# A change to a kernel

A Trainium2 kernel in raw Bass. Each change is traced through the code before it is run; then its result is given, and at the end why.

## The inputs

From the reference program:

~~~python
D_MODEL = 1024
BATCH = 1
SEQ = 1024
DEPTH = 2
GRID_W = 64
CTX_LEN = 256
N_EVEN = (DEPTH + 1) // 2
N_ODD = DEPTH // 2
D_FF = -(-(8 * D_MODEL) // (3 * 256)) * 256
NORM_EPS = 1e-6
D_HY = D_MODEL // 2
HY_ORDER = 2
HY_SHORT = 3
HY_EMB = 33
HY_BANDS = (HY_EMB - 1) // 2
HY_FILTER_ORDER = 64
HY_FAST_DECAY = 0.3
HY_SLOW_DECAY = 1.5
HY_TARGET = 1e-2
MLA_HEADS = 8
MLA_NOPE = 64
MLA_ROPE = 32
MLA_V = 64
MLA_Q_RANK = 384
MLA_KV_RANK = 256
MLA_SCALE = (MLA_NOPE + MLA_ROPE) ** -0.5
ROPE_AXIS = MLA_ROPE // 2
ROPE_BASE = 10000.0
Q_BLOCK = 128
EVEN_IN = (HY_ORDER + 1) * D_HY + MLA_Q_RANK + MLA_KV_RANK + MLA_ROPE
EVEN_MIX = D_HY + MLA_HEADS * MLA_V
D_RNN = 1280
RG_BLOCKS = 10
RG_BW = D_RNN // RG_BLOCKS
RG_CONV = 4
RG_C = 8.0
kernel_name = 'hybrid_hyena_mla_rglru_flow_block'
~~~

The reference program's inputs, by name, type and shape:

~~~text
x: float32 [1, 1024, 1024]
c: float32 [1, 1024]
ctx: float32 [1, 256, 1024]
c_ctx: float32 [1024]
ada_w: float32 [2, 1024, 6144]
ada_b: float32 [2, 6144]
norm1_g: float32 [2, 1024]
norm2_g: float32 [2, 1024]
ffn_w_in: float32 [2, 1024, 5632]
ffn_w_out: float32 [2, 2816, 1024]
ev_w_in: float32 [1, 1024, 2208]
hy_short_w: float32 [1, 3, 1536]
hy_short_b: float32 [1, 1536]
hy_w1: float32 [1, 33, 64]
hy_b1: float32 [1, 64]
hy_w2: float32 [1, 64, 64]
hy_b2: float32 [1, 64]
hy_w3: float32 [1, 64, 1024]
hy_freq: float32 [1, 64]
hy_bias: float32 [1, 2, 512]
mla_q_norm_g: float32 [1, 384]
mla_w_uq: float32 [1, 384, 768]
mla_kv_norm_g: float32 [1, 256]
mla_w_ukv: float32 [1, 256, 1024]
mla_qk_g_q: float32 [1, 96]
mla_qk_g_k: float32 [1, 96]
ev_w_out: float32 [1, 1024, 1024]
rg_w_in: float32 [1, 1024, 2560]
rg_conv_w: float32 [1, 4, 1280]
rg_conv_b: float32 [1, 1280]
rg_w_a: float32 [1, 2, 10, 128, 128]
rg_b_a: float32 [1, 2, 1280]
rg_w_x: float32 [1, 2, 10, 128, 128]
rg_b_x: float32 [1, 2, 1280]
rg_lambda: float32 [1, 2, 1280]
rg_w_out: float32 [1, 1280, 1024]
~~~

## The kernel

This version passes the check below. Parts that the changes do not touch are left out, as marked.

~~~python
import math
from contextlib import ExitStack, contextmanager
import numpy as np
import concourse.bass as bass
from concourse import mybir
F32 = mybir.dt.float32
F32R = mybir.dt.float32r
ACT = mybir.ActivationFunctionType
ALU = mybir.AluOpType
AX_X = mybir.AxisListType.X
P = 128
D = 1024
KT = D // P
LAT, CTX = 1024, 256
T = LAT + CTX
# ... lines 16 to 19 left out
HG = 2
GROUPS = HT // HG
# ... lines 22 to 24 left out
NOPE, VD, HEADS = 64, 64, 8
QD = NOPE + ROPE
# ... lines 27 to 29 left out
RT = D_RNN // P
HID_F = 64
EMB = 33
GRID_W = 64
BANK = 512
CHUNKS = {T: [(0, 512), (512, 512), (1024, 256)], LAT: [(0, 512), (512, 512)]}
# ... lines 36 to 50 left out
BASE = 16512
# ... lines 52 to 57 left out
H0 = X0 + KT * T
R0 = H0 + 2 * KT * T
END = (229368 - BASE) // 32 * 8
ATT0 = END - 4 * T
# ... lines 62 to 69 left out
assert _at <= SS0
# ... lines 71 to 78 left out
for _p in PHASES:
    _p.w0, _p.a0, _p.last = _w, _a, _p is PHASES[-1]
# ... lines 81 to 84 left out
class Steps:
    def __init__(self, eng, sem):
        self.eng, self.sem, self.n, self.extra = eng, sem, 0, 0
# ... lines 88 to 94 left out
    @contextmanager
    def loop(self, count, per):
        before = self.n
        with self.eng.Fori(0, count) as i:
            self.extra = i * per
            yield i
        assert self.n == before + per, (self.n - before, per)
        self.extra, self.n = 0, before + count * per
class Kernel:
    def __init__(self, nc, ctx, dram):
        self.nc, self.ctx, self.d, self.placed = nc, ctx, dram, {}
        self.bank = ctx.enter_context(nc.psum_tensor("bank", [P, 8, BANK], F32))
        self.acc = [self.bank[:, 3 * s:3 * s + 3, :].rearrange("p b n -> p (b n)") for s in range(2)]
        self.w = [self.at(f"w_raw{s}", W0 + s * WS, [P, WS]) for s in range(2)]
        self.w_hi = [self.at(f"w_hi{s}", S0 + 2 * s * WS, [P, WS], F32R) for s in range(2)]
        self.w_lo = [self.at(f"w_lo{s}", S0 + (2 * s + 1) * WS, [P, WS], F32R) for s in range(2)]
        self.x = self.at("x", X0, [P, KT, T])
        self.h_hi = self.at("h_hi", H0, [P, KT, T], F32R)
        self.h_lo = self.at("h_lo", H0 + KT * T, [P, KT, T], F32R)
        self.ss = self.at("ss", SS0, [P, T])
        self.c = c = {name: self.at("c_" + name, at, [P, n]) for name, (at, n) in CONSTS.items()}
        self.ident, self.ones, self.mods, self.coef = c["ident"], c["ones"], c["mods"], c["coef"]
        self.gains, self.ada_b, self.cc, self.silu_c = c["gains"], c["ada_b"], c["cc"], c["silu_c"]
        self.hy_w, self.hy_b, self.mlp = c["hy_w"], c["hy_b"], c["mlp"]
        self.g_lat, self.stat, self.rstd = c["g_lat"], c["stat"], c["rstd"]
        self.rg_w, self.rg_b, self.rg_ba = c["rg_w"], c["rg_b"], c["rg_ba"]
        self.rg_lam, self.rg_sp = c["rg_lam"], c["rg_sp"]
        self.w_full = [self.sem(f"weights_landed{s}") for s in range(2)]
        self.split_hi = [self.sem(f"weights_hi{s}") for s in range(2)]
        self.split_lo = [self.sem(f"weights_lo{s}") for s in range(2)]
        self.half_done, self.hi_ready, self.h_mid = self.sem("half_done"), self.sem("hi_ready"), self.sem("h_mid")
        self.acc_full = [self.sem(f"sums_ready{s}") for s in range(2)]
        self.acc_free = [self.sem(f"sums_read{s}") for s in range(2)]
        self.stat_full, self.ms_ready, self.sd_ready = self.sem("stat_full"), self.sem("ms_ready"), self.sem("sd_ready")
        self.rstd_ready, self.bc_full, self.rr_ready = self.sem("rstd_ready"), self.sem("bc_full"), self.sem("rr_ready")
        self.xr_ready, self.h_ready = self.sem("xr_ready"), self.sem("h_ready")
# ... lines 131 to 137 left out
        assert X0 + 9664 + NT * ROPE <= H0
        self.hy_z = self.at("h_z", R0, [P, CT, T])
        self.hy_gate = self.at("h_gate", H0, [P, CT, T])
        self.hy_spec = self.at("h_spec", H0 + 5120, [P, 14, D_HY])
        self.hy_tf = self.at("h_tf", H0 + 12288, [P, TAB])
        self.hy_landed, self.hy_spec_in, self.hy_gate_in = self.sem("y_landed"), self.sem("y_spec_in"), self.sem("y_gate_in")
        self.m_landed, self.m_folded = self.sem("m_landed"), self.sem("m_folded")
    def at(self, name, word, shape, dt=F32):
        key = (word, tuple(shape), str(dt))
        if key not in self.placed:
            self.placed[key] = self.nc.alloc_sbuf_tensor_at(name, shape, dt, offset=BASE + 4 * word)
        return self.placed[key]
    def sem(self, name):
        return self.ctx.enter_context(self.nc.semaphore(name))
# ... lines 152 to 154 left out
def load_next(k, e, p):
    for s in range(2):
        e.wait_ge(k.split_lo[s], p + 1)
        e.dma_start(k.w[s][:, :], k.d["weights"][p + 1, s]).then_inc(k.w_full[s], 16)
def load_weights(k, e, ph):
    with e.Fori(0, ph.pairs - 1 if ph.last else ph.pairs) as i:
        load_next(k, e, i + ph.w0)
def full(use):
    return use + 2
def split_hi(k, e, s, pair, sem, count):
    e.wait_ge(k.w_full[s], pair * 16 + 16)
    e.wait_ge(sem, count)
    e.activation(k.w_hi[s][:, :], k.w[s][:, :], ACT.Copy).then_inc(k.split_hi[s], 1)
def split_lo(k, e, s, pair):
    e.wait_ge(k.split_hi[s], pair + 1)
    e.tensor_tensor(k.w_lo[s][:, :], k.w[s][:, :], k.w_hi[s][:, :].bitcast(F32), ALU.subtract
                    ).then_inc(k.split_lo[s], 1)
def product(k, e, s, out, kt, rhs, tokens, at=0, stride=P, first=True, last=True, ready=None, base=0):
    for kk in range(kt):
        if ready:
            e.wait_ge(ready, base + kk + 1)
        hi, lo = rhs(kk)
        c1 = at + kk * stride
        passes = ((k.w_hi[s], hi), (k.w_hi[s], lo), (k.w_lo[s], hi))
        for n, (w, x) in enumerate(passes):
            for c, m in CHUNKS[tokens]:
# ... lines 181 to 186 stand in the diff
        e.wait_ge(k.split_lo[s], pair + 1)
        e.wait_ge(k.acc_free[s], use + 1)
    for kk, s in FIRST_ORDER:
        if s == 0:
            e.wait_ge(ready, base + kk + 1)
        hi, lo = rhs(kk)
        c1 = kk * P
        passes = ((k.w_hi[s], hi), (k.w_hi[s], lo), (k.w_lo[s], hi))
        for n, (w, x) in enumerate(passes):
            for c, m in CHUNKS[tokens[s]]:
                mm = e.matmul(k.acc[s][:, c:c + m], w[:, c1:c1 + P], x[:, c:c + m],
                              start=(kk == 0 and n == 0), stop=(kk == KT - 1 and n == 2))
        if kk == KT - 1:
            mm.then_inc(k.acc_full[s], 1)
def item(k, e, s, pair, use, rhs, tokens, ready=None, base=0):
    e.wait_ge(k.split_lo[s], pair + 1)
    e.wait_ge(k.acc_free[s], use + 1)
    product(k, e, s, k.acc[s], KT, rhs, tokens, ready=ready, base=base).then_inc(k.acc_full[s], 1)
NORM_TILES = [NT, NT, NT, LAT // P]
class Norm:
    def __init__(self, k, n):
        self.n, self.tiles = n, NORM_TILES[n]
        self.tokens = self.tiles * P
        self.chunks = CHUNKS[self.tokens]
        self.rr = k.at(f"rr{n}", R0 + T, [P, T])
        self.xr = k.at(f"xr{n}", R0 + 2 * T, [P, 2, T])
        self.bcs = sum(len(CHUNKS[t * P]) for t in NORM_TILES[:n])
        self.h_base = n * KT
    def tensor(self, k, e):
        if k.sqs:
            e.wait_ge(k.ss_done, k.sqs)
        for j in range(self.tiles):
            mm = e.matmul(k.bank[:, 6, j:j + 1], k.ss[:, j * P:(j + 1) * P], k.ones[:, 0:1], start=True, stop=True)
        mm.then_inc(k.stat_full, 1)
        e.wait_ge(k.rstd_ready, self.n + 1)
        for c, (c0, n) in enumerate(self.chunks):
            if c == 2:
                e.wait_ge(k.rr_ready, self.bcs + 1)
            for j in range(c0 // P, (c0 + n) // P):
                at = j * P - c0
                mm = e.matmul(k.bank[:, 7 - c % 2, at:at + P], k.rstd[:, j:j + 1].to_broadcast([P, P]), k.ident[:, :],
                              start=True, stop=True)
            mm.then_inc(k.bc_full, 1)
    def vector(self, k, e):
# ... lines 231 to 236 left out
        def low(kk):
            e.wait_ge(k.hi_ready, self.h_base + kk + 1)
            e.tensor_tensor(k.h_lo[:, kk, 0:self.tokens], self.xr[:, kk % 2, 0:self.tokens],
                            k.h_hi[:, kk, 0:self.tokens].bitcast(F32), ALU.subtract).then_inc(k.h_ready, 1)
        for kk in range(KT):
            if kk >= 2:
                low(kk - 2)
                e.wait_ge(k.h_ready, self.h_base + kk - 1)
            e.tensor_tensor(self.xr[:, kk % 2, 0:self.tokens], k.x[:, kk, 0:self.tokens], self.rr[:, 0:self.tokens],
                            ALU.mult).then_inc(k.xr_ready, 1)
        low(KT - 2)
        low(KT - 1)
    def scalar(self, k, e):
# ... lines 250 to 252 left out
        for c, (c0, m) in enumerate(self.chunks):
            e.wait_ge(k.bc_full, self.bcs + c + 1)
            e.activation(self.rr[:, c0:c0 + m], k.bank[:, 7 - c % 2, 0:m], ACT.Copy).then_inc(k.rr_ready, 1)
        for kk in range(KT):
            e.wait_ge(k.xr_ready, self.h_base + kk + 1)
            for who, (c0, c1) in enumerate(((0, LAT), (LAT, T))[:1 + (self.tokens > LAT)]):
                at = (n * 2 + who) * 2 * KT + kk
                half = self.xr[:, kk % 2, c0:c1]
                ins = e.activation(half, half, ACT.Identity, scale=k.coef_a(n, who, kk), bias=k.coef_b(n, who, kk))
            ins.then_inc(k.h_mid, 1)
            e.wait_ge(k.h_mid, self.h_base + kk + 1)
            e.activation(k.h_hi[:, kk, 0:self.tokens], self.xr[:, kk % 2, 0:self.tokens], ACT.Copy
# ... lines 265 to 267 left out
class Stream:
    def __init__(self, k):
        words = KT * ADA_M * P
        assert H0 + 30080 + ADA_M * P <= END - words and words <= 4 * WS
        self.w = [k.at(f"ada_w{s}", at, [P, KT, ADA_M * P]) for s, at in enumerate((S0, END - words))]
        self.full = [k.sem(f"ada_landed{s}") for s in range(2)]
        self.sums = [k.sem(f"ada_sums{s}") for s in range(2)]
        self.read = [k.sem(f"ada_read{s}") for s in range(2)]
        self.stored = [k.sem(f"ada_stored{s}") for s in range(2)]
        self.columns = [k.sem(f"ada_columns{s}") for s in range(2)]
        self.row = [k.at(f"ada_row{s}", H0 + 28544 + s * ADA_M * P, [P, ADA_M * P]) for s in range(2)]
# ... lines 279 to 281 left out
        self.made = self.copied = 0
    def load(self, k, e):
        for s in range(2):
            e.dma_start(self.w[s][:, :, :], k.d["ada_w"][s]).then_inc(self.full[s], 16)
        with e.Fori(0, ADA_LOADS // 2 - 1) as i:
            for s in range(2):
                e.wait_ge(self.sums[s], i + 1)
                e.dma_start(self.w[s][:, :, :], k.d["ada_w"][i * 2 + (s + 2)]).then_inc(self.full[s], 16)
    def products(self, k, e, count):
        with e.Fori(0, count) as n:
            i = n + self.made
            for s in range(2):
                e.wait_ge(self.full[s], i * 16 + 16)
                e.wait_ge(self.stored[s], i + 1)
                for half in range(2):
                    for j in range(4):
                        kk = 4 * half + j
                        mm = e.matmul(self.group[s][j], k.silu_c[:, 32 * kk:32 * kk + 32], self.w[s][:, kk, :],
                                      start=(half == 0), stop=(half == 1))
                mm.then_inc(self.sums[s], 1)
# ... lines 302 to 307 left out
        self.made += count
    def copy(self, k, e, count):
        with e.Fori(0, count) as n:
            i = n + self.copied
# ... lines 312 to 318 left out
        self.copied += count
# ... lines 320 to 335 left out
    def add(o, a, b, lag=0):
# ... lines 337 to 396 left out
def prologue(k):
# ... lines 398 to 430 left out
    before = [sum(npos[p] for p, _ in jobs[:j]) for j in range(5)]
    with nc.Block() as block:
# ... lines 433 to 454 left out
        def _(e):
            for s in range(2):
                e.sem_inc(k.acc_free[s], 1)
                e.sem_inc(k.acc_full[s], 1)
            e.wait_ge(landed, 64)
            for c, n in CHUNKS[T]:
                mm = e.matmul(k.acc[0][0:HID_F, c:c + n], w12[0:EMB, 0:HID_F], zin[0:EMB, c:c + n], start=True, stop=True)
            mm.then_inc(mm_full, 1)
# ... lines 463 to 465 left out
            for c, n in CHUNKS[T]:
                mm = e.matmul(k.acc[0][0:HID_F, c:c + n], w12[0:HID_F, HID_F:2 * HID_F], tmp[0:HID_F, c:c + n],
                              start=True, stop=True)
            mm.then_inc(mm_full, 1)
# ... lines 470 to 495 left out
        def _(e):
# ... lines 497 to 505 left out
            def reduce_angle(sums, n):
                rows = slice(0, HID_F)
# ... lines 508 to 514 left out
                e.tensor_scalar(arg[rows, :], arg[rows, :], PI, -PI, ALU.min, ALU.max).then_inc(arg_ready, 1)
# ... lines 516 to 518 left out
            for order in range(2):
# ... lines 520 to 536 left out
                e.sem_inc(xh_ready, 1)
                e.wait_ge(spec_full, before[j + 1])
                butterfly_ctx(e, steps, hw[:, M_LAT:NT], xh)
                e.sem_inc(xh_ready, 1)
# ... lines 541 to 578 left out
        def _(e):
            e.memset(k.silu_c[:, :], 0.0).then_inc(padded, 1)
            for s in range(2):
                e.sem_inc(ada.stored[s], 1)
# ... lines 583 to 589 left out
def even_in(k):
# ... lines 591 to 598 left out
    HP = 6
    taps = k.hy_w[:, :].rearrange("p (m t) -> p m t", t=3)
    with nc.Block() as block:
# ... lines 602 to 612 left out
        def _(e):
# ... lines 614 to 616 left out
            def centres(i, s):
                e.wait_ge(k.acc_full[s], full(i + a0))
# ... lines 619 to 625 left out
            for j in range(LT + 1):
                s, pair = j % 2, HP + j // 2
                if pair + 1 < ph.pairs:
                    split_hi(k, e, s, w0 + pair + 1, k.acc_full[s], full(a0 + pair))
                e.wait_ge(k.acc_full[s], full(a0 + pair))
                if j < LT:
                    e.activation(lat[:, j, :], k.acc[s][:, 0:T], ACT.Copy).then_inc(k.acc_free[s], 1)
                else:
                    e.activation(rope[0:ROPE, :], k.acc[s][0:ROPE, 0:T], ACT.Copy).then_inc(k.acc_free[s], 1)
        @block.vector
        def _(e):
# ... lines 637 to 640 left out
            with steps.loop(HP, 6) as i:
                for s in range(2):
# ... lines 643 to 645 left out
                    for a, b in ((0, LAT), (LAT, T)):
                        for tap, lo, hi, sh in ((0, a + 1, b, -1), (2, a, b - 1, 1)):
# ... lines 648 to 653 left out
                            else:
                                ins.then_inc(k.acc_free[s], 1)
                    e.wait_ge(k.acc_free[s], i + (a0 + 2))
                    e.sem_inc(done, 1)
# ... lines 658 to 662 left out
        def _(e):
            e.sem_inc(uc_free, 2)
            e.wait_ge(k.xr_ready, norm.h_base + KT)
            latent_inputs(k, e)
            with e.Fori(0, HP) as i:
                for s in range(2):
# ... lines 669 to 671 left out
                    e.sem_inc(uc_free, 1)
# ... lines 673 to 681 left out
    for kk in range(3):
        e.tensor_scalar(k.wq[:, kk, :], k.wq[:, kk, :], k.g_lat[:, kk:kk + 1], None, ALU.mult).then_inc(k.m_folded, 1)
    for kk in range(2):
        e.tensor_scalar(k.wkv[:, kk, :], k.wkv[:, kk, :], k.g_lat[:, 3 + kk:4 + kk], None, ALU.mult).then_inc(k.m_folded, 1)
def latents(k):
# ... lines 687 to 695 left out
    at = R0 + 8000
# ... lines 697 to 718 left out
    tokens = lambda a, t: a[0:QD, :, t * P:(t + 1) * P].rearrange("p (b h) c -> p b h c", b=2)
    with nc.Block() as block:
# ... lines 721 to 725 left out
        def _(e):
            def products(t):
# ... lines 728 to 742 left out
                for kk in range(LT):
                    c = 384 if kk < 3 else 386
                    mm = e.matmul(k.bank[:, 4 * s, c:c + 1], sqc[:, s, kk, :], k.ones[:, 0:1],
                                  start=kk in (0, 3), stop=kk in (2, 4))
                mm.then_inc(sums, 1)
            def turn(t):
# ... lines 749 to 751 left out
                for h in range(HEADS):
                    mm = e.transpose(k.bank[0:QD, 4 * s + h // 4, (h % 4) * P:(h % 4 + 1) * P], qb[:, s, h, :], k.ident[:, :])
                mm.then_inc(trq_full, 1)
                for h in range(HEADS):
                    mm = e.transpose(k.bank[0:QD, 4 * s + 2 + h // 4, (h % 4) * P:(h % 4 + 1) * P], kb[:, s, h, :],
                                     k.ident[:, :])
                mm.then_inc(trk_full, 1)
# ... lines 759 to 765 left out
        def _(e):
# ... lines 767 to 770 left out
            def queries_out(t):
                e.wait_ge(trq_full, t + 1)
                e.activation(tokens(qT, t), turned(t % 2, 0), ACT.Copy).then_inc(q_out, 1)
# ... lines 774 to 793 left out
        def _(e):
            steps = Steps(e, steps_sem)
            def keys_out(t):
                e.wait_ge(trk_full, t + 1)
                e.tensor_copy(tokens(kT, t), turned(t % 2, 1)).then_inc(k_out, 1)
# ... lines 799 to 844 left out
def attention(k):
# ... lines 846 to 851 left out
    acc = k.at("a_psum", R0 + 5120, [P, 2, 2, BANK])
# ... lines 853 to 857 left out
    DEPTH = 7
# ... lines 859 to 901 left out
    with nc.Block() as block:
# ... lines 903 to 912 left out
        def _(e):
            def high(h):
# ... lines 915 to 936 left out
        def _(e):
            def scores(h, j):
# ... lines 939 to 944 left out
                for c, m in CHUNKS[T] if j < 8 else [(LAT, CTX)]:
                    out = c if j < 8 else 0
                    mm = e.matmul(score_sums(h, j)[:, out:out + m], q, k_hi[h % 2][0:QD, c:c + m], start=True, stop=True)
                mm.then_inc(s_full, 1)
# ... lines 949 to 952 left out
            def spread(h, p):
                e.wait_ge(mx_done, h * NT + 2 * p + 2 if h or p == 4 else 8)
                out = free_slot(row_slot[h, p])
                for n in range(2):
                    j = 2 * p + n
                    mm = e.matmul(out[:, n * P:(n + 1) * P], mx[:, h % 2, j:j + 1].to_broadcast([P, P]), ident_r[:, :],
                                  start=True, stop=True)
                mm.then_inc(slot_full, 1)
            def transposed(u):
# ... lines 962 to 968 left out
                for i, (a, b) in enumerate(passes):
                    mm = e.matmul(out[:, 0:m], a[n][0:QD + 1, kt * P:(kt + 1) * P], b[n][0:QD + 1, q0:q0 + m],
                                  start=(i == 0), stop=(i == 2))
                mm.then_inc(slot_full, 1)
            def values(h, kt):
                if kt == 0 and h >= 2:
                    e.wait_ge(att_done, 2 * (h - 1))
                for c in range(2):
                    u = h * UNITS + 2 * kt + c
                    e.wait_ge(slot_read, unit_slot[u] + 1)
                    mm = e.matmul(k.bank[64 * c:64 * c + 64, 6 + h % 2, :], v[:, kt, h * VD:(h + 1) * VD], pT[:, u % DEPTH, :],
                                  start=(kt == 0), stop=(kt == NT - 1))
                mm.then_inc(pv_done, 1)
            def context(h):
# ... lines 983 to 985 left out
                for n in range(2):
                    probs = pT[:, (u + n) % DEPTH, 0:CTX]
                    e.matmul(out[0:64, 0:CTX], v[:, 8 + n, h * VD:(h + 1) * VD], probs, start=(n == 0), stop=(n == 1))
                    mm = e.matmul(out[64:128, 0:CTX], k.ones[:, 0:64], probs, start=(n == 0), stop=(n == 1))
                mm.then_inc(slot_full, 1)
            def row_sums(h):
                e.wait_ge(sum_done, (h + 1) * ADDS)
                out = free_slot(sum_slot[h])
                for c in range(2):
                    mm = e.matmul(out[64 * c:64 * c + 64, :], k.ones[:, 0:64], acc[:, h % 2, c, :], start=True, stop=True)
                mm.then_inc(slot_full, 1)
# ... lines 997 to 1022 left out
        def _(e):
            def maximum(h, j):
                e.wait_ge(s_full, h * NT + j + 1)
                e.reduce_max(mx[:, h % 2, j:j + 1], score_sums(h, j)[:, 0:T if j < 8 else CTX], AX_X).then_inc(mx_done, 1)
# ... lines 1027 to 1038 left out
            def scale(h, c):
                e.wait_ge(ri_ready, 2 * h + 2)
                e.wait_ge(pv_done, (h + 1) * NT)
                rows = slice(64 * c, 64 * c + 64)
                e.tensor_tensor(attT[64 * (h % 2):64 * (h % 2) + 64, h // 2, c * BANK:(c + 1) * BANK],
                                k.bank[rows, 6 + h % 2, :], rs[rows, :], ALU.mult).then_inc(att_done, 1)
# ... lines 1045 to 1095 left out
        def _(e):
# ... lines 1097 to 1112 left out
            def context(h):
# ... lines 1114 to 1117 left out
                e.activation(ctx_raw[:, :], k.bank[:, slot_bank(slot), 0:CTX], ACT.Copy).then_inc(slot_read, 1)
# ... lines 1119 to 1131 left out
def hyena(k):
    nc, d = k.nc, k.d
    CH = D_HY // 2
    z, gate, spec, tf = k.hy_z, k.hy_gate, k.hy_spec, k.hy_tf
# ... lines 1136 to 1163 left out
    with nc.Block() as block:
# ... lines 1165 to 1177 left out
        def _(e):
            e.wait_ge(landed, 32)
            for pair in pairs:
# ... lines 1181 to 1199 left out
                for j, part, order, h in pair:
# ... lines 1201 to 1203 left out
                    for c in range(2):
# ... lines 1205 to 1207 left out
                        for pos, r in enumerate(resid[part]):
                            o = yo[part][r]
                            mm = inverse(e, ti, ys[h], r, pos, c, out[:, o:o + (P if r in (0, 6) else 2 * P)])
                        mm.then_inc(yr_full, 1)
        @block.scalar
        def _(e):
            for pair in pairs:
                for j, part, order, h in pair:
# ... lines 1216 to 1219 left out
                for j, part, order, h in pair:
# ... lines 1221 to 1224 left out
        def _(e):
# ... lines 1226 to 1247 left out
            def back_lat(yr, cv, i_tmp):
                y = lambda r, im=0, n=P: yr[:, :, YO_LAT[r] + im * P:YO_LAT[r] + im * P + n]
                buf = lambda n, w=P: i_tmp[:, n * 256:n * 256 + 2 * w].rearrange("p (c t) -> p c t", c=2)
                ps, qw = buf(0, 2 * P), buf(2, 2 * P)
                u, v = [buf(4 + n) for n in range(3)], [buf(7 + n) for n in range(3)]
                ev, od, od2 = [buf(10), buf(11)], [buf(12), buf(13)], [spare[:, n] for n in range(2)]
# ... lines 1254 to 1298 left out
            for pair in pairs:
                for j, part, order, h in pair:
# ... lines 1301 to 1305 left out
                    e.sem_inc(xh_ready, 1)
                e.wait_ge(spec_in, 16 * (j // 2 + 1))
                for j, part, order, h in pair:
                    products(j, part, h)
                for j, part, order, h in pair:
# ... lines 1311 to 1315 left out
                    e.tensor_tensor(z[:, 2 * h:2 * h + 2, t0:t0 + n], cv[h][:, :, 0:n],
                                    gate[:, 2 * h:2 * h + 2, t0:t0 + n], ALU.mult).then_inc(z_ready, 1)
                    e.wait_ge(z_ready, j + 1)
        @block.gpsimd
        def _(e):
            for j, (part, order, h) in enumerate(jobs):
# ... lines 1322 to 1326 left out
def gate_rows(k, layer, part):
    gates = k.mods[:, 96 * layer:96 * layer + 96].rearrange("p (m w) -> p m w", w=2)
    return gates[:, 8 * part:8 * part + 8, :]
def add_branch(k, e, s, m, gate, old, tokens):
    for n, (a, b) in enumerate(((0, LAT), (LAT, T))[:1 + (tokens > LAT)]):
        ins = e.scalar_tensor_tensor(out=k.x[:, m, a:b], in0=k.acc[s][:, a:b], scalar=gate(m, n),
                                     in1=old[:, m, a:b], op0=ALU.mult, op1=ALU.add)
    ins.then_inc(k.acc_free[s], 1)
def square_tile(k, e, s, m, use, base, sq, tokens):
    e.wait_ge(k.acc_free[s], use + 2)
    e.wait_ge(k.ss_done, base + m - 1)
    e.activation(sq[:, s, 0:tokens], k.x[:, m, 0:tokens], ACT.Square).then_inc(k.sq_ready, 1)
def sum_squares(k, e, cleared, base, sq, tokens):
    e.memset(k.ss[:, 0:tokens], 0.0).then_inc(cleared, 1)
    e.wait_ge(cleared, 1)
    for m in range(KT - 1):
        e.wait_ge(k.sq_ready, base + m + 1)
        e.tensor_tensor(k.ss[:, 0:tokens], k.ss[:, 0:tokens], sq[:, m % 2, 0:tokens], ALU.add).then_inc(k.ss_done, 1)
        e.wait_ge(k.ss_done, base + m + 1)
def last_square(k, e, base, sq, tokens):
    e.wait_ge(k.sq_ready, base + KT)
    e.wait_ge(k.ss_done, base + KT - 1)
    e.tensor_tensor(k.ss[:, 0:tokens], k.ss[:, 0:tokens], sq[:, (KT - 1) % 2, 0:tokens], ALU.add).then_inc(k.ss_done, 1)
def even_out(k):
# ... lines 1351 to 1354 left out
    z = k.at("h_z", R0, [P, CT, T])
    attT = k.at("attT", ATT0, [P, 4, T])
    sq = k.at("sq_ev", R0 + CT * T, [P, 2, T])
    source = lambda kk: z[:, kk, :] if kk < CT else attT[:, kk - CT, :]
    rows = gate_rows(k, 0, 2)
    with nc.Block() as block:
# ... lines 1361 to 1366 left out
        def _(e):
            with e.Fori(0, ph.pairs) as i:
                for s in range(2):
                    item(k, e, s, i + w0, i + a0, k.rhs_h, T, ready=z_ready, base=0)
        @block.scalar
        def _(e):
            split_hi(k, e, 0, w0, k.acc_full[0], a0 + 1)
            for kk in range(KT):
                e.activation(k.h_hi[:, kk, :], source(kk), ACT.Copy).then_inc(z_hi, 1)
            with e.Fori(0, ph.pairs) as i:
                for s in range(2):
                    split_hi(k, e, 1 - s, i + (w0 + s), k.acc_full[1 - s], i + (a0 + 1 + s))
                    square_tile(k, e, s, i * 2 + s, i + a0, base, sq, T)
        @block.vector
        def _(e):
            split_lo(k, e, 0, w0)
            for kk in range(KT):
                e.wait_ge(z_hi, kk + 1)
                e.tensor_tensor(k.h_lo[:, kk, :], source(kk), k.h_hi[:, kk, :].bitcast(F32), ALU.subtract
                                ).then_inc(z_ready, 1)
            e.wait_ge(x_in, 16)
            with e.Fori(0, ph.pairs) as i:
                for s in range(2):
                    split_lo(k, e, 1 - s, i + (w0 + s))
                    e.wait_ge(k.acc_full[s], full(i + a0))
                    add_branch(k, e, s, i * 2 + s, lambda m, n: rows[:, m, n:n + 1], k.x, T)
            last_square(k, e, base, sq, T)
        @block.gpsimd
        def _(e):
            sum_squares(k, e, cleared, base, sq, T)
    k.sqs += KT
def ffn(k, layer):
    nc, d, ph = k.nc, k.d, PH[f"ffn{layer}"]
    w0, a0, last = ph.w0, ph.a0, ph.last
    base = k.sqs
    tokens = T if layer == 0 else LAT
    norm = Norm(k, 2 * layer + 1)
    hid_hi = [k.at(f"hid_hi{n}", R0 + 2 * n * HG * T, [P, HG, T], F32R) for n in range(2)]
    hid_lo = [k.at(f"hid_lo{n}", R0 + (2 * n + 1) * HG * T, [P, HG, T], F32R) for n in range(2)]
    sg = k.at("silu_gate", R0 + 4 * HG * T, [P, T])
# ... lines 1407 to 1413 stand in the diff
    in_at = lambda g: (g * 3 + (w0 - 1), g * 6 + (a0 - 4))
    out_at = lambda g: (g * 3 + (w0 + 4), g * 6 + (a0 + 4))
    end = GROUPS - 1
    end_at = (w0 + 3 * end + 2, a0 + 6 * end + 2)
    def schedule(e, take_in, take_out):
        take_in(0, 0, (w0, a0), True)
        with e.Fori(0, end // 2) as b:
            for n in range(2):
                g = b * 2 + n
                take_in(g + 1, (n + 1) % 2, in_at(g + 1))
                take_out(g, n, out_at(g), False)
        take_out(end, 0, end_at, True)
    with nc.Block() as block:
        @block.sync
        def _(e):
            load_weights(k, e, ph)
        @block.tensor
        def _(e):
            norm.tensor(k, e)
            def take_in(g, buf, at, first=False):
                for t in range(HG):
                    if first and t == 0:
# ... lines 1436 to 1442 stand in the diff
                for m in range(KT):
                    s = m % 2
# ... lines 1445 to 1452 stand in the diff
            split_hi(k, e, 1, w0, k.acc_full[1], a0 + 1)
            norm.scalar(k, e)
            def take_in(g, buf, at, first=False):
                for t in range(HG):
                    early = first and t == 0
                    if early:
                        split_hi(k, e, 0, at[0] + (t + 1), k.acc_full[0], full(at[1] + t))
                    else:
# ... lines 1461 to 1466 stand in the diff
                    e.wait_ge(hid_ready, g * HG + (t + 1))
                    e.activation(hid_hi[buf][:, t, 0:tokens], hid[:, 0:tokens], ACT.Copy).then_inc(hi_done, 1)
            def take_out(g, buf, at, ends):
                split_hi(k, e, 1, at[0], k.acc_full[1], at[1] + 1)
                for m in range(KT):
                    s, use = m % 2, at[1] + m // 2
                    if m == half and not (ends and last):
                        split_hi(k, e, 0, at[0] + 1, k.acc_full[1], full(at[1] + (half // 2 - 1)))
                    if ends and not last:
                        square_tile(k, e, s, m, use, base, sq, tokens)
                    if ends and last:
                        e.wait_ge(k.acc_free[s], use + 2)
                        e.dma_start(d["out"][:, m, :], k.x[:, m, 0:LAT]).then_inc(stored, 16)
                if ends and last:
                    e.wait_ge(stored, 16 * KT)
            schedule(e, take_in, take_out)
        @block.vector
        def _(e):
            split_lo(k, e, 1, w0)
            norm.vector(k, e)
            e.sem_inc(lo_done, 1)
            def take_in(g, buf, at, first=False):
# ... lines 1489 to 1497 stand in the diff
                    e.wait_ge(hid_ready, g * HG + (t + 1))
                    e.sem_inc(k.acc_free[1], 1)
                    e.wait_ge(hi_done, g * HG + (t + 1))
                    e.tensor_tensor(hid_lo[buf][:, t, 0:tokens], hid[:, 0:tokens],
                                    hid_hi[buf][:, t, 0:tokens].bitcast(F32), ALU.subtract).then_inc(lo_done, 1)
            def take_out(g, buf, at, ends):
                for s in range(2):
                    e.wait_ge(k.acc_free[s], at[1] + 1)
                split_lo(k, e, 1, at[0])
                for m in range(KT):
# ... lines 1508 to 1513 stand in the diff
            schedule(e, take_in, take_out)
        if not last:
            @block.gpsimd
            def _(e):
                e.wait_ge(k.stat_full, norm.n + 1)
                sum_squares(k, e, cleared, base, sq, tokens)
    if not last:
        k.sqs += KT
def rg_lru(k):
    nc, d, ph = k.nc, k.d, PH["rg_in"]
    w0, a0 = ph.w0, ph.a0
    norm = Norm(k, 2)
    y = k.at("y", X0, [P, RT, LAT])
    a = k.at("rg_a", R0, [P, 2, T])
    th = k.at("rg_th", R0 + 2 * T, [P, 2, T])
    rg = k.at("rg_g", R0 + 4 * T, [P, 4, T])
    xc = k.at("rg_xc", R0 + 8 * T, [P, T])
    gw = k.at("rg_gw", R0 + 9 * T, [P, 4, P])
    gw_hi = k.at("rg_gw_hi", R0 + 9 * T + 4 * P, [P, 4, P], F32R)
    gw_lo = k.at("rg_gw_lo", R0 + 9 * T + 8 * P, [P, 4, P], F32R)
    assert 9 * T + 12 * P <= END - R0
    xc_hi, xc_lo = k.at("rg_xc_hi", R0 + 7 * T, [P, T], F32R), k.at("rg_xc_lo", SS0, [P, T], F32R)
# ... lines 1536 to 1544 left out
    with nc.Block() as block:
# ... lines 1546 to 1556 left out
        def _(e):
            norm.tensor(k, e)
            def gate_products(i):
                e.wait_ge(gw_lo_done, i + 1)
                e.wait_ge(xc_hi_done, i + 1)
                for g in range(4):
                    s = g % 2
                    e.wait_ge(k.acc_free[s], i * 3 + (a0 + 2 + g // 2))
                    for p, (w, x) in enumerate(((gw_hi, xc_hi), (gw_lo, xc_hi), (gw_hi, xc_lo))):
                        if p == 2 and g == 0:
                            e.wait_ge(xc_lo_done, i + 1)
                        for c, n in CHUNKS[T]:
                            mm = e.matmul(k.acc[s][:, c:c + n], w[:, g, :], x[:, c:c + n], start=(p == 0), stop=(p == 2))
                    mm.then_inc(k.acc_full[s], 1)
            first_pair(k, e, w0, a0, k.rhs_h, (T, LAT), k.h_ready, norm.h_base)
            gate_products(0)
            with e.Fori(0, RT - 1) as b:
                item(k, e, 0, b + (w0 + 1), b * 3 + (a0 + 3), k.rhs_h, T)
                item(k, e, 1, b + (w0 + 1), b * 3 + (a0 + 3), k.rhs_h, LAT)
                gate_products(b + 1)
        @block.scalar
        def _(e):
            split_hi(k, e, 1, w0, k.acc_full[1], a0 + 1)
            norm.scalar(k, e)
            e.wait_ge(kept, 16)
            e.sem_inc(y_done, 1)
            e.sem_inc(mixed, 1)
            def branches(i):
                e.wait_ge(k.acc_full[0], full(i * 3 + a0))
                e.activation(xc[:, :], k.acc[0][:, 0:T], ACT.Identity, scale=taps[:, i, 2:3],
                             bias=k.rg_b[:, bass.ds(i, 1)]).then_inc(centre, 1)
                split_hi(k, e, 0, i + (w0 + 1), k.acc_full[0], full(i * 3 + a0))
                e.wait_ge(gw_in, i * 16 + 16)
                e.wait_ge(k.acc_full[1], i * 3 + (a0 + 1))
# ... lines 1591 to 1593 left out
                e.wait_ge(k.acc_full[1], full(i * 3 + a0))
                e.activation(y[:, i, :], k.acc[1][:, 0:LAT], ACT.Gelu_apprx_tanh).then_inc(k.acc_free[1], 1)
            def gates(i, more):
                e.wait_ge(mixed, i + 1)
                for g in range(4):
                    s = g % 2
                    e.wait_ge(k.acc_full[s], full(i * 3 + (a0 + 1 + g // 2)))
                    e.activation(rg[:, g, :], k.acc[s][:, 0:T], ACT.Sigmoid, bias=bias[:, i, g:g + 1]
                                 ).then_inc(k.acc_free[s], 1)
                for s in range(2):
                    e.wait_ge(k.acc_free[s], i * 3 + (a0 + 4))
                e.sem_inc(sig, 1)
# ... lines 1606 to 1612 left out
                if more:
                    split_hi(k, e, 1, i + (w0 + 1), k.acc_full[1], i * 3 + (a0 + 4))
# ... lines 1615 to 1625 left out
        def _(e):
            steps = Steps(e, steps_sem)
            split_lo(k, e, 1, w0)
            norm.vector(k, e)
            def convolution(i):
                e.wait_ge(centre, i + 1)
                n = 0
                for tap, sh in ((0, -2), (1, -1), (3, 1)):
                    for lo0, hi0 in ((0, LAT), (LAT, T)):
                        lo, hi = lo0 + max(0, -sh), hi0 - max(0, sh)
                        ins = e.scalar_tensor_tensor(out=xc[:, lo:hi], in0=k.acc[0][:, lo + sh:hi + sh],
# ... lines 1637 to 1641 left out
                        else:
                            ins.then_inc(k.acc_free[0], 1)
                steps.settle()
                e.wait_ge(k.acc_free[0], i * 3 + (a0 + 2))
                e.sem_inc(conv, 1)
            def block_of(i, more):
# ... lines 1648 to 1650 left out
                e.sem_inc(gated, 1)
# ... lines 1652 to 1655 left out
                if more:
                    split_lo(k, e, 1, i + (w0 + 1))
# ... lines 1658 to 1660 left out
                e.sem_inc(mixed, 1)
                if more:
                    convolution(i + 1)
                    halves(i + 1)
                    split_lo(k, e, 0, i + (w0 + 2))
# ... lines 1666 to 1671 left out
                e.sem_inc(y_done, 1)
# ... lines 1673 to 1679 left out
            split_lo(k, e, 0, w0 + 1)
# ... lines 1681 to 1683 left out
def rg_out(k):
# ... lines 1685 to 1689 left out
    y_hi = k.at("y_hi", H0, [P, RT, LAT], F32R)
    y_lo = k.at("y_lo", H0 + RT * LAT, [P, RT, LAT], F32R)
    x_old = k.at("x_old", R0, [P, KT, LAT])
    sq = k.at("sq_rg", R0 + KT * LAT, [P, 2, LAT])
    rows = gate_rows(k, 1, 2)
    half = RT // 2
    with nc.Block() as block:
# ... lines 1697 to 1702 left out
        def _(e):
            with e.Fori(0, KT // 2) as i:
                for s in range(2):
                    for h in range(2):
                        e.wait_ge(k.split_lo[h], i * 2 + (w0 + s + 1))
                        if h == 0:
                            e.wait_ge(k.acc_free[s], i + (a0 + 1))
                        rhs = lambda kk: (y_hi[:, h * half + kk, :], y_lo[:, h * half + kk, :])
                        product(k, e, h, k.acc[s], half, rhs, LAT, first=(h == 0), last=(h == 1), ready=y_ready,
                                base=h * half).then_inc(k.acc_full[s] if h else k.half_done, 1)
# ... lines 1713 to 1722 left out
        def _(e):
# ... lines 1724 to 1729 left out
            with e.Fori(0, KT // 2) as i:
                for s in range(2):
                    split_lo(k, e, 1, i * 2 + (w0 + s))
                    split_lo(k, e, 0, i * 2 + (w0 + s + 1))
                    e.wait_ge(k.acc_full[s], full(i + a0))
# ... lines 1735 to 1770 left out
def _filter_constants():
    zs, wins = [], []
    for length, n in ((LAT, N_LAT), (CTX, N_CTX)):
        kk = np.arange(length, dtype=np.float32)
# ... lines 1775 to 1778 left out
        half = length // 2
# ... lines 1780 to 1796 left out
def _tiles(w, m=P):
    kk, mm = w.shape
# ... lines 1799 to 1871 left out
~~~

## The check

Each version is built for the chip and then run in the instruction-level simulator with its race detector on. The run must end, and the outputs must be finite and agree with the reference within bounds. A version can fail by a data race, a semaphore race, a deadlock, NaN or inf, wrong values, a read of memory that it has not written, or a refusal by the build. The simulator fills memory that was never written with NaN and refuses most reads of bytes that still belong to an earlier tile.

## Change 1, to the kernel above

~~~diff
--- before.py
+++ after.py
@@ -181,6 +181,22 @@
                 mm = e.matmul(out[:, c:c + m], w[:, c1:c1 + P], x[:, c:c + m],
                               start=(first and kk == 0 and n == 0), stop=(last and kk == kt - 1 and n == 2))
     return mm
+def joined(k, e, s, out, kt, pair, at=0, stride=P):
+    tail = out[:, LAT:LAT + 2 * CTX].rearrange("p (h c) -> p h c", h=2)
+    for kk in range(kt):
+        c1, first, last = at + kk * stride, kk == 0, kk == kt - 1
+        high, low, x = k.w_hi[s][:, c1:c1 + P], k.w_lo[s][:, c1:c1 + P], pair[:, :, kk, :]
+        e.matmul(tail, high, x[:, :, LAT:T], start=first, stop=False)
+        e.matmul(out[:, LAT:T], low, x[:, 0, LAT:T], start=False, stop=last)
+        for n, (w, half) in enumerate(((high, 0), (high, 1), (low, 0))):
+            for c, m in CHUNKS[LAT]:
+                mm = e.matmul(out[:, c:c + m], w, x[:, half, c:c + m], start=(first and n == 0), stop=(last and n == 2))
+    return mm
+def join(k, e, s, part, copied, count, sem):
+    out = k.acc[s]
+    e.tensor_copy(part[:, :], out[:, T:T + CTX]).then_inc(copied, 1)
+    e.wait_ge(copied, count)
+    e.tensor_tensor(out[:, LAT:T], out[:, LAT:T], part[:, :], ALU.add).then_inc(sem, 1)
 FIRST_ORDER = [(kk, s) for kk in range(KT - 2) for s in range(2)] + [(kk, s) for s in range(2) for kk in (KT - 2, KT - 1)]
 def first_pair(k, e, pair, use, rhs, tokens, ready, base):
     for s in range(2):
@@ -1407,7 +1423,14 @@
     hid = k.at("hid", R0 + 4 * HG * T + T, [P, T])
     sq = k.at("sq_ffn", R0 + 2 * HG * T, [P, 2, T])
     assert GROUPS % 2 == 1 and 4 * HG * T + 2 * T <= END - R0
+    both = tokens > LAT
+    h_pair = k.at("h_pair", H0, [P, 2, KT, T], F32R)
+    hid_pair = [k.at(f"hid_pair{n}", R0 + 2 * n * HG * T, [P, 2, HG, T], F32R) for n in range(2)]
     hid_ready, hi_done, lo_done = (k.sem(f"{n}{layer}") for n in ("ffn_hid", "ffn_hid_hi", "ffn_hid_lo"))
+    gate_joined, up_joined, out_joined = (k.sem(f"ffn_{n}_joined{layer}") for n in ("gate", "up", "out"))
+    gate_copied, up_copied = (k.sem(f"ffn_{n}_copied{layer}") for n in ("gate", "up"))
+    part = k.at("ffn_part", R0 + 4 * HG * T + 2 * T, [P, CTX])
+    assert 4 * HG * T + 2 * T + CTX <= END - R0
     cleared, stored = k.sem(f"ffn_cleared{layer}"), k.sem(f"ffn_stored{layer}")
     rows = gate_rows(k, layer, 5)
     half = KT // 2
@@ -1436,7 +1459,12 @@
                         first_pair(k, e, w0, a0, k.rhs_h, (tokens, tokens), k.h_ready, norm.h_base)
                         continue
                     for s in range(2):
-                        item(k, e, s, at[0] + t, at[1] + t, k.rhs_h, tokens)
+                        if both:
+                            e.wait_ge(k.split_lo[s], at[0] + (t + 1))
+                            e.wait_ge(k.acc_free[s], at[1] + (t + 1))
+                            joined(k, e, s, k.acc[s], KT, h_pair).then_inc(k.acc_full[s], 1)
+                        else:
+                            item(k, e, s, at[0] + t, at[1] + t, k.rhs_h, tokens)
             def take_out(g, buf, at, ends):
                 e.wait_ge(lo_done, g * HG + (HG + 1))
                 rhs = lambda kk: (hid_hi[buf][:, kk, :], hid_lo[buf][:, kk, :])
@@ -1445,8 +1473,11 @@
                     if m % half == 0:
                         e.wait_ge(k.split_lo[m // half], at[0] + 1)
                     e.wait_ge(k.acc_free[s], at[1] + (m // 2 + 1))
-                    product(k, e, m // half, k.acc[s], HG, rhs, tokens, at=m % half * P, stride=half * P
-                            ).then_inc(k.acc_full[s], 1)
+                    if both:
+                        mm = joined(k, e, m // half, k.acc[s], HG, hid_pair[buf], at=m % half * P, stride=half * P)
+                    else:
+                        mm = product(k, e, m // half, k.acc[s], HG, rhs, tokens, at=m % half * P, stride=half * P)
+                    mm.then_inc(k.acc_full[s], 1)
             schedule(e, take_in, take_out)
         @block.scalar
         def _(e):
@@ -1461,6 +1492,8 @@
                         split_hi(k, e, 1, at[0] + t, k.acc_full[1], at[1] + (t + 1))
                     e.wait_ge(k.acc_full[0], full(at[1] + t))
                     e.wait_ge(k.acc_free[1], at[1] + (t + 1))
+                    if both:
+                        e.wait_ge(gate_joined, g * HG + (t + 1))
                     e.activation(sg[:, 0:tokens], k.acc[0][:, 0:tokens], ACT.Silu).then_inc(k.acc_free[0], 1)
                     if not early:
                         split_hi(k, e, 0, at[0] + (t + 1), k.acc_full[0], full(at[1] + t))
@@ -1489,9 +1522,23 @@
                 for t in range(HG):
                     if not (first and t == 0):
                         split_lo(k, e, 1, at[0] + t)
+                    if both:
+                        e.wait_ge(k.acc_full[0], full(at[1] + t))
+                        if first and t == 0:
+                            e.sem_inc(gate_copied, 1)
+                            e.sem_inc(gate_joined, 1)
+                        else:
+                            join(k, e, 0, part, gate_copied, g * HG + (t + 1), gate_joined)
                     split_lo(k, e, 0, at[0] + (t + 1))
                     e.wait_ge(k.acc_free[0], at[1] + (t + 2))
                     e.wait_ge(k.acc_full[1], full(at[1] + t))
+                    if both:
+                        if first and t == 0:
+                            e.sem_inc(up_copied, 1)
+                            e.sem_inc(up_joined, 1)
+                        else:
+                            join(k, e, 1, part, up_copied, g * HG + (t + 1), up_joined)
+                        e.wait_ge(up_joined, g * HG + (t + 1))
                     e.wait_ge(lo_done, g * HG + (t + 1))
                     e.tensor_tensor(hid[:, 0:tokens], sg[:, 0:tokens], k.acc[1][:, 0:tokens],
                                     ALU.mult).then_inc(hid_ready, 1)
@@ -1508,6 +1555,10 @@
                     if m == half and not (ends and last):
                         split_lo(k, e, 0, at[0] + 1)
                     e.wait_ge(k.acc_full[m % 2], full(at[1] + m // 2))
+                    if both:
+                        e.scalar_tensor_tensor(out=k.x[:, m, LAT:T], in0=k.acc[m % 2][:, T:T + CTX], scalar=rows[:, m, 1:2],
+                                               in1=k.x[:, m, LAT:T], op0=ALU.mult, op1=ALU.add).then_inc(out_joined, 1)
+                        e.wait_ge(out_joined, g * KT + (m + 1))
                     add_branch(k, e, m % 2, m, lambda m, n: rows[:, m, n:n + 1], k.x, tokens)
                 if ends and not last:
                     last_square(k, e, base, sq, tokens)
~~~

### Trace

1. The diff, in order:
 - New `joined` (TensorE): writes `out[:, 1024:1536]` as a [P, 2, 256] view, then `out[:, 1024:1280]`, then the two latent chunks.
 - New `join` (VectorE): copies PSUM columns 1280:1536 to `part`, then adds `part` into columns 1024:1280.
 - `ffn` setup: names `h_pair`, `hid_pair0/1`, `part`; five semaphores per layer; an assert.
 - Tensor `take_in` and `take_out`: `joined` when `both`.
 - Scalar `take_in`: a wait on `gate_joined`.
 - Vector `take_in`: joins of `acc[0]` and `acc[1]`, with `sem_inc` on the first trip.
 - Vector `take_out`: an extra `scalar_tensor_tensor` into `k.x[:, m, LAT:T]` with `out_joined`.

2. Do the pair views cover the right bytes? `h_pair` is at H0, shape [P, 2, 8, 1280]. Index 1 starts 8*1280 = 10240 words on, and `h_lo` is at `H0 + KT * T`, the same word. `hid_pair{n}` is at `R0 + 2*n*HG*T`; its second half starts HG*T = 2560 words later, which is `hid_lo[n]`. Writers are the F32R activations into `h_hi`/`hid_hi` and the F32R subtractions into `h_lo`/`hid_lo`. The bytes and dtype match. The names differ from the writers' names, but placement is by fixed offset and the kernel overlays its storage throughout. `h_pair` bytes are all written by `norm`: `first_pair` waits on `h_ready` for every kk before any `joined` on the same queue.

3. Is the widened matmul legal? `x[:, :, LAT:T]` is [P, 2, 256], 512 moving columns, inner step 1, outer step 10240 or 2560 elements, both within 16 bits. The output view is columns 1024..1535 of `acc[s]`. With `bank[:, 3*s:3*s+3]`, that is all of bank 2 (s=0) or bank 5 (s=1), one bank, disjoint from banks 6 and 7 of the norm.

4. Are the accumulation flags right? For kk=0 the tail has `start=True`, which clears and writes all 512 columns. The following `low` matmul has `start=False` into columns 1024:1280, whose bits are now set, so it adds. For kk=7 the tail adds, and the last `low` adds with `stop=True`. Columns 1280:1536 hold Σ high·lo; columns 1024:1280 hold Σ high·hi + low·hi. No second start falls in bank 2. Banks 0 and 1 start at `first and n == 0`, once each. Columns 1280:1536 never carry a `stop` of their own: does that spoil the read? The Trainium skill's PSUM page says `last_mm` behaves as the plain flag, and the bank's final matmul does carry stop. The sum of three passes is what `product` computes. Nothing numerical changes beyond the order of adding.

5. Space for `part`: words 8*1280 + 2*1280 = 12800 to 13056 after R0. `rg_lru` asserts `9 * T + 12 * P <= END - R0`: 11520 + 1536 = 13056, the same number, in the passing code. Zero words are needed beyond that, so the new assert holds. In `ffn`, `sg` ends at R0+11520 and `hid` at R0+12800. `rg_lru` uses this range beside `rg_xc_lo` at SS0, a sign that SS0 lies elsewhere. No overlap appears in the printed lines.

6. Gate join ordering, first trip (g=0, t=0). `first_pair` writes only columns 0:1280, so no join must run. Vector waits `acc_full[0] >= a0+2`, then raises `gate_copied` and `gate_joined` to 1. Scalar waits `gate_joined >= 1`. The up side does the same; `up_joined` is 1 and the wait for 1 passes.

7. t=1, g=0: Tensor runs `joined` on `acc[0]` after `acc_free[0] >= a0+2`. Vector waits `acc_full[0] >= a0+3`, copies and makes `gate_copied` 2, waits for 2, adds, makes `gate_joined` 2. Scalar's wait is 0*2+2 = 2, then Silu reads `acc[0]`. Middle trip, g=1, t=0: counts 3. Last group, g=end, t=1: 2*end+2, one increment per trip. These counts agree everywhere, since `take_in` runs for g = 0 once and then `g + 1` through end.

8. Could VectorE and another engine be in bank 2 together? TensorE's next use of `acc[0]` waits for `acc_free[0]`, raised by Silu, which follows `gate_joined`. ScalarE enters only after that wait. Meanwhile TensorE writes banks 3 to 5. For bank 5, VectorE joins after `acc_full[1]`; Silu is on `acc[0]`; `acc_free[1]` is raised by Vector after `hid_ready`. No pair is left open.

9. Is `part` reused too early? The up copy writes `part` after the gate add has read it. Between them stands `e.wait_ge(k.acc_free[0], at[1] + (t + 2))`, whose increment comes from Silu, which waited for `gate_joined`. The next gate copy follows `e.wait_ge(up_joined, ...)`. Both same-engine hazards have a semaphore. The hid multiply after the up add is also behind `up_joined`.

10. Can the waits form a cycle? Vector's new wait on `acc_full[0]` needs Tensor, which needs `split_lo[0] >= at[0]+t+1` and `acc_free[0] >= at[1]+t+1`. The first was issued by Vector in the preceding trip (pair at[0]+t), by the preceding `take_out` or, for the first trip, in `even_out`. Scalar's `split_hi` for slot 1 precedes its wait on `gate_joined`, so Vector's `split_lo(1)` can run before the join. On the first trip (g=0, t=0) the early `split_hi(0)` also precedes it. On every other trip, Scalar's `split_hi(0)` comes after Silu; Vector's `split_lo(0)` comes after the join. No cycle.

11. `take_out`: with g=0, m=0, Vector waits `acc_full[0]`, does x += acc[1280:1536]*rows[:, m, 1:2], raises `out_joined` to 1 and waits 1, then `add_branch` adds columns 0:1280 with gate n=1 for the context half. Distributing the gate over both partial sums gives the right value. At g=end, m=7 the count is end*8+8. `acc_free` rises only in `add_branch`, after the `out_joined` wait, so Tensor and `square_tile` stay behind both. One PSUM input and one SBUF input are legal.

12. Weight order: `joined` in `take_out` uses `at=m % half * P, stride=half * P`, the same c1 as `product`; slot `m // half` is unchanged, and the final matmul returned finishes last, since matmuls complete in program order by the TensorE page. Its increment therefore covers the tail matmuls.

13. Layer 1: `both` is False, so old paths run; the views come from the `placed` cache and the semaphores sit unused. Ten semaphores are added; the total cannot be formed from the printed lines.

14. Weighing: no fault was found. The riskiest new access is the VectorE in-place add into bank 2 beside Silu, closed by `e.wait_ge(gate_joined, g * HG + (t + 1))`. Residual doubt lies in the unseen semaphore total and in the unstopped upper half of the bank. The forecast is a pass.

Verdict before the run: it passes the check (chance of passing: 85 in 100).

### Result

The version read memory that it had not written, or went out of bounds.

~~~text
RuntimeError: Attempt to read data for sbuf tensor h_pair_8446 (id: 122) accessed memory that's potentially conflicting with
  - h_hi_56 (line 148, 
~~~

## Trying a fix

The message refuses a read through `h_pair_8446` of bytes that conflict with `h_hi_56`, allocated at line 148, in `at`; it is cut there. `at` keys its cache on word, shape and dtype, so [P, 2, KT, T] at H0 is a new tensor beside `h_hi` and `h_lo`. `norm` writes those bytes through the two old tensors, and `joined` then reads them through a tensor nobody wrote. Step 2 matched bytes and dtype, but ownership follows the tensor. The line `h_pair = k.at("h_pair", ...)` set it off; `hid_pair` repeats it over `hid_hi` and `hid_lo`. A repair must make writers and readers use one tensor. Making the halves views of the pair does this where they are named, leaving every use and the widened matmul alone.

~~~diff
--- before.py
+++ after.py
@@ -110,6 +110,6 @@
         self.w_lo = [self.at(f"w_lo{s}", S0 + (2 * s + 1) * WS, [P, WS], F32R) for s in range(2)]
         self.x = self.at("x", X0, [P, KT, T])
-        self.h_hi = self.at("h_hi", H0, [P, KT, T], F32R)
-        self.h_lo = self.at("h_lo", H0 + KT * T, [P, KT, T], F32R)
+        self.h_pair = self.at("h_pair", H0, [P, 2, KT, T], F32R)
+        self.h_hi, self.h_lo = (self.h_pair[:, n, :, :] for n in range(2))
         self.ss = self.at("ss", SS0, [P, T])
         self.c = c = {name: self.at("c_" + name, at, [P, n]) for name, (at, n) in CONSTS.items()}
@@ -1418,6 +1418,6 @@
     tokens = T if layer == 0 else LAT
     norm = Norm(k, 2 * layer + 1)
-    hid_hi = [k.at(f"hid_hi{n}", R0 + 2 * n * HG * T, [P, HG, T], F32R) for n in range(2)]
-    hid_lo = [k.at(f"hid_lo{n}", R0 + (2 * n + 1) * HG * T, [P, HG, T], F32R) for n in range(2)]
+    hid_pair = [k.at(f"hid_pair{n}", R0 + 2 * n * HG * T, [P, 2, HG, T], F32R) for n in range(2)]
+    hid_hi, hid_lo = ([pair[:, n, :, :] for pair in hid_pair] for n in range(2))
     sg = k.at("silu_gate", R0 + 4 * HG * T, [P, T])
     hid = k.at("hid", R0 + 4 * HG * T + T, [P, T])
@@ -1425,6 +1425,5 @@
     assert GROUPS % 2 == 1 and 4 * HG * T + 2 * T <= END - R0
     both = tokens > LAT
-    h_pair = k.at("h_pair", H0, [P, 2, KT, T], F32R)
-    hid_pair = [k.at(f"hid_pair{n}", R0 + 2 * n * HG * T, [P, 2, HG, T], F32R) for n in range(2)]
+    h_pair = k.h_pair
     hid_ready, hi_done, lo_done = (k.sem(f"{n}{layer}") for n in ("ffn_hid", "ffn_hid_hi", "ffn_hid_lo"))
     gate_joined, up_joined, out_joined = (k.sem(f"ffn_{n}_joined{layer}") for n in ("gate", "up", "out"))
~~~

Writes by `norm`, `even_out` and the `hid` splits now go through the same tensors that `joined` reads, so neither pair is read under another owner. No bytes move and no semaphore is added. The risk is a left-out use of `k.h_hi` that needs a tensor rather than a view, though the printed uses only slice it, or a later fault that this read hid, such as the unstopped upper half of the bank. A pass is likely. Chance of passing: 80 in 100.

The patched version passed the check.

The run confirms that sharing one tensor between writers and readers removes the refusal and that it hid no second fault that the check finds; the patched version was not run on a chip. The addresses are unchanged, so the patch only quiets the check while the program does the same. It gives up no overlap and no part of the change. The `hid_pair` hunk was not tested alone.

## Why change 1 failed

The rule that decides is the check's own: most reads of bytes that still belong to an earlier tile are refused, whatever values lie there, and the read by the matmuls of `joined` is among them. Before the change, the products in `take_out` read through `hid_hi` and `hid_lo`, the tensors that the splits write.

By the code the addresses are equal, both F32R, and the `h_ready` waits in `first_pair` precede the read on the same queue. A chip would read the intended values.

The trace in hindsight. Step 2 went wrong. It saw that "The names differ from the writers' names, but placement is by fixed offset and the kernel overlays its storage throughout", and closed on equal bytes and dtype. It assumed that an overlay may be read without a write under its own tensor. The key that `at` forms includes the shape, and step 2 did not carry it through.

Step 14 carried the error of step 2 on: it found no fault and put its doubt in the semaphore total and the unstopped upper half of the bank. The patched version keeps both as they were and passes.

The counts hold: `part` ends at word 12800 + 256 = 13056 after R0, `gate_joined` and `up_joined` end at `2*end+2` (the first trip raises them without a join), `out_joined` ends at `end*8+8`, and ten semaphores are added. The deciding orders of steps 4 and 6 to 12 fit the patched version, which keeps that code.

To carry over. When a change adds a tensor over bytes that existing tensors write, check whether the allocator returns the same tensor or a new one, and whether the bytes are written through it before its first read; equal addresses and dtype do not satisfy this checker.
